# A change to a kernel

A Trainium2 kernel in Tile. Each change is traced through the code before it is run; then its result is given, and at the end why.

## The inputs

From the reference program:

~~~python
D_MODEL = 1024
BATCH = 1
SEQ = 1024
DEPTH = 2
GRID_W = 64
CTX_LEN = 256
HEAD_DIM = 64
ATT_WIDTH = D_MODEL // 2
ML_WIDTH = D_MODEL // 4
POOL_WIDTH = D_MODEL - ATT_WIDTH - ML_WIDTH
MIX_WIDTH = ATT_WIDTH + ML_WIDTH + POOL_WIDTH
ATT_HEADS = ATT_WIDTH // HEAD_DIM
ATT_KV_HEADS = ATT_HEADS // 4
KV_WIDTH = ATT_KV_HEADS * HEAD_DIM
ML_HEADS = ML_WIDTH // HEAD_DIM
POOL_WINDOWS = (2, 4, 8, 16)
POOL_GROUPS = len(POOL_WINDOWS)
POOL_GROUP_DIM = POOL_WIDTH // POOL_GROUPS
N_GATES = 4 * ML_HEADS
IN_SPLITS = (ATT_WIDTH, KV_WIDTH, KV_WIDTH, ML_WIDTH, ML_WIDTH, ML_WIDTH, ML_WIDTH, N_GATES, POOL_WIDTH)
IN_WIDTH = sum(IN_SPLITS)
IN_OFFSETS = tuple(int(o) for o in np.cumsum(IN_SPLITS)[:-1])
D_FF = -(-8 * D_MODEL // (3 * 256)) * 256
Q_BLOCK = 128
CHUNK = 128
ROPE_THETA = 10000.0
EPS = 1e-6
kernel_name = 'hymba_style_attn_mlstm_pool_prefix_dit'
F32 = jnp.float32
_drawn_inputs = setup_inputs
def setup_inputs(seed: int = 0) -> dict:
    key = jax.random.key(seed)
    ks = jax.random.split(key, 22)
    def dense(k, shape, fan_in, mult=1.0):
        return mult * jax.random.normal(k, shape, F32) * fan_in ** -0.5
    def gain(k, shape):
        return 1.0 + 0.05 * jax.random.normal(k, shape, F32)
    f_bias = jnp.linspace(3.0, 6.0, ML_HEADS, dtype=F32)
    gate_base = jnp.stack([jnp.zeros_like(f_bias), f_bias, jnp.zeros_like(f_bias), f_bias])
    b_gates = (gate_base[None] + 0.1 * jax.random.normal(ks[8], (DEPTH, 4, ML_HEADS), F32)).reshape(DEPTH, N_GATES)
    return {
        'x': jax.random.normal(ks[0], (BATCH, SEQ, D_MODEL), F32),
        'c': jax.random.normal(ks[1], (BATCH, D_MODEL), F32),
        'ctx': jax.random.normal(ks[2], (BATCH, CTX_LEN, D_MODEL), F32),
        'c_ctx': jax.random.normal(ks[3], (D_MODEL,), F32),
        'w_ada': dense(ks[4], (DEPTH, D_MODEL, 6 * D_MODEL), D_MODEL, 0.5),
        'b_ada': 0.02 * jax.random.normal(ks[5], (DEPTH, 6 * D_MODEL), F32),
        'norm_mix': gain(ks[6], (DEPTH, D_MODEL)),
        'w_in': dense(ks[7], (DEPTH, D_MODEL, IN_WIDTH), D_MODEL),
        'b_gates': b_gates,
        'q_norm': gain(ks[9], (DEPTH, HEAD_DIM)),
        'k_norm': gain(ks[10], (DEPTH, HEAD_DIM)),
        'ml_norm': gain(ks[11], (DEPTH, ML_WIDTH)),
        'pool_w': dense(ks[12], (DEPTH, POOL_GROUPS, POOL_GROUP_DIM, POOL_GROUP_DIM), POOL_GROUP_DIM),
        'pool_scale': 1.0 + 0.1 * jax.random.normal(ks[13], (DEPTH, POOL_WIDTH), F32),
        'w_out': dense(ks[14], (DEPTH, MIX_WIDTH, D_MODEL), MIX_WIDTH),
        'norm_ffn': gain(ks[15], (DEPTH, D_MODEL)),
        'w_ffn_gate': dense(ks[16], (DEPTH, D_MODEL, D_FF), D_MODEL),
        'w_ffn_up': dense(ks[17], (DEPTH, D_MODEL, D_FF), D_MODEL),
        'w_ffn_down': dense(ks[18], (DEPTH, D_FF, D_MODEL), D_FF),
        'final_norm': gain(ks[19], (D_MODEL,)),
    }
def setup_inputs(seed=0):
    import zlib
    import numpy as np
    out = dict(_drawn_inputs(seed))
    spreads = {}
    factors = {'norm_mix': 3.081, 'q_norm': 8.0, 'k_norm': 8.0, 'ml_norm': 8.0, 'pool_scale': 2.879}
    for name, (base, spread) in spreads.items():
        noise = np.random.default_rng([zlib.crc32(name.encode()), seed]).standard_normal(out[name].shape)
        drawn = base * np.exp(spread * noise) if base else spread * noise
        out[name] = __import__('jax').numpy.asarray(drawn.astype(out[name].dtype))
    for name, factor in factors.items():
        out[name] = (out[name] * factor).astype(out[name].dtype)
    return out
~~~

## The kernel

This version passes the check below. Parts that the changes do not touch are left out, as marked.

~~~python
from contextlib import ExitStack
import numpy as np
import concourse.bass as bass
import concourse.tile as tile
from concourse import mybir
from concourse._compat import with_exitstack
F32 = mybir.dt.float32
F16 = mybir.dt.float16
BF16 = mybir.dt.bfloat16
AF = mybir.ActivationFunctionType
ALU = mybir.AluOpType
AX = mybir.AxisListType
PSUM = bass.MemoryType.PSUM
DRAM = bass.MemoryType.DRAM
P = 128
# ... lines 16 to 19 left out
NK = D // P
# ... lines 21 to 29 left out
SH = 16.0
INV = 1.0 / (SW * SH)
# ... lines 32 to 61 left out
            invw[p, i] = 1.0 / w
            for j in range(8):
                edge[p, i, j] = w / min(w, j + w // 2)
                edge[p, i, 8 + j] = w / min(w, w // 2 + 8 - j)
    bd = np.zeros((P, P))
    bd[:64, :64] = 1.0 / HD
    bd[64:, 64:] = 1.0 / HD
    f = lambda a: np.ascontiguousarray(a, np.float32)
    return {"t_cs": f(cs), "t_idn": f(np.eye(P)), "t_msk": f(msk), "t_lsel": f(lsel),
            "t_rmask": f(rmask.reshape(R, 40)), "t_edge": f(edge), "t_invw": f(invw), "t_bd": f(bd)}
@with_exitstack
def hybrid_kernel(ctx: ExitStack, tc: tile.TileContext, I, out, dbg=None):
    nc = tc.nc
    V, S, G, TE, DMA = nc.vector, nc.scalar, nc.gpsimd, nc.tensor, nc.sync
    MUL, ADD, SUB, MAX, MIN = ALU.mult, ALU.add, ALU.subtract, ALU.max, ALU.min
    dbg = dbg or {}
    con = ctx.enter_context(tc.tile_pool(name="con", bufs=1))
    big = ctx.enter_context(tc.tile_pool(name="big", bufs=1))
    wk = ctx.enter_context(tc.tile_pool(name="wk", bufs=2))
    dram = ctx.enter_context(tc.tile_pool(name="dram", bufs=1, space=DRAM))
    cur = {}
    F2K = {"g": 8, "s": 6}
    PFB, PHB, PTB = 2, 3, 5
    def phase(kind):
        if "stack" in cur:
            cur["stack"].close()
        st = cur["stack"] = ExitStack()
        cur["kind"] = kind
        cur["w"] = st.enter_context(tc.tile_pool(name="ph" + kind, bufs=1))
        cur["b"] = st.enter_context(tc.tile_pool(name="psb", bufs=8 if kind == "g" else 2, space=PSUM))
        if kind == "s":
            cur["sst"] = st.enter_context(ExitStack())
            cur["s"] = cur["sst"].enter_context(tc.tile_pool(name="pss", bufs=2, space=PSUM))
    def split_banks():
        cur["sst"].close()
        cur["s"] = cur["sst"].enter_context(tc.tile_pool(name="psw", bufs=1, space=PSUM))
    ctx.callback(lambda: cur["stack"].close())
    def bank(name="bk"):
        return cur["b"].tile([P, 512], F32, tag="bk", name=name)
    def bank3(name="S"):
        return cur["s"].tile([P, 1536], F32, tag="S", name=name)
    def gbank(n, name="gb"):
        return (bank(name) if cur["kind"] == "g" else bank3(name))[:, :n]
    def pt_(shape, dt, tag, bufs=1, name=None):
        return cur["w"].tile(list(shape), dt, tag=tag, name=name or tag, bufs=bufs)
    def f2k(shape=(P, 512), dt=F32, name="f2k"):
        return pt_(shape, dt, "f2k", F2K[cur["kind"]], name)
    mm = TE.matmul
    order = mybir.DependencyInfo(mybir.DependencyClass.NoSync, mybir.DependencyReason.DATA)
    tabs = {"last": [], "pre": None, "kind": None}
    def after(i, j):
        tc.add_manual_dep(i, j.name, order, reason="table order")
    def preload():
        p = S.preload_act_table_set("natural_log_exp_and_others").ins
        for j in tabs["last"]:
            after(p, j)
        tabs.update(pre=p, last=[], kind="el")
    def act(o, i, f=AF.Copy, **kw):
        if f in (AF.Exp, AF.Ln) and tabs["kind"] != "el":
            preload()
        b = S.activation(o, i, f, **kw).ins
        if f in (AF.Exp, AF.Ln):
            after(b, tabs["pre"])
            tabs["last"] = tabs["last"][-7:] + [b]
        elif f in (AF.Tanh, AF.Silu):
            if tabs["kind"] != f:
                for j in tabs["last"]:
                    after(b, j)
                tabs.update(last=[], kind=f)
            for j in tabs["last"][-1:]:
                after(b, j)
            tabs["last"] = [b]
    def stt(o, a, s, b, o0, o1):
        V.scalar_tensor_tensor(o, a, s, b, op0=o0, op1=o1)
    def tt(o, a, b, op, e=None):
        (e or V).tensor_tensor(o, a, b, op=op)
    def dump(key, ap):
        if key in dbg:
            DMA.dma_start(out=dbg[key], in_=ap)
# ... lines 141 to 144 left out
    def chain(gen):
        prev = tabs.get("norm")
        def run():
            while prev in threads:
                yield
            yield from gen
        tabs["norm"] = spawn(run())
        return tabs["norm"]
    def pump(n=1):
        for _ in range(n):
            for g in list(threads):
                try:
                    next(g)
                except StopIteration:
                    threads.remove(g)
    def drain(g=None):
        while (g in threads) if g is not None else threads:
            if g is None:
                pump()
            else:
                try:
                    next(g)
# ... lines 167 to 169 left out
    T1 = big.tile([P, NK, 2, NTOK], F16, name="T1")
    T2 = big.tile([P, NK, 2, NTOK], F16, name="T2")
    X = big.tile([P, NK, NTOK], F32, name="X")
    xin = T1.rearrange("p k a t -> p (k a t)").bitcast(F32)
    idn = con.tile([P, P], F32, name="idn")
    def x_dma(i):
        DMA.dma_start(out=xin[:, i * D:(i + 1) * D], in_=I["x"][0, i * P:(i + 1) * P] if i < 8 else I["ctx"][0, (i - 8) * P:(i - 7) * P])
    ssx = con.tile([P, 10, 2], F32, name="ssx")
    rx = con.tile([P, 3, 10], F32, name="rx")
    def x_tile(i):
        for g in range(2):
            act(f2k((P, 512), F32, "sqx"), xin[:, i * D + g * 512:i * D + g * 512 + 512], AF.Square, accum_out=ssx[:, i, g:g + 1])
        for g in range(2):
            pb = bank("px")
            for k in range(4):
                TE.transpose(pb[:, k * P:(k + 1) * P], xin[:, i * D + (4 * g + k) * P:i * D + (4 * g + k + 1) * P], idn)
# ... lines 186 to 190 left out
    vrow = f2k((P, P), F32, "vrow")
    vrow2 = f2k((16, P), F32, "vrow2")
    vrow3 = f2k((8, P), F32, "vrow3")
    for i, nm in enumerate(("c", "c_ctx")):
        src = I[nm]
        src = src.rearrange("b (k p) -> (b k) p", p=P) if nm == "c" else src.rearrange("(k p) -> k p", p=P)
        DMA.dma_start(out=vrow2[8 * i:8 * i + 8], in_=src)
    DMA.dma_start(out=idn, in_=I["t_idn"])
    S.dma_start(out=vrow[0:96], in_=I["b_ada"].rearrange("l (j p) -> (l j) p", p=P))
    S.dma_start(out=vrow[96:112], in_=I["norm_mix"].rearrange("l (k p) -> (l k) p", p=P))
    S.dma_start(out=vrow[112:128], in_=I["norm_ffn"].rearrange("l (k p) -> (l k) p", p=P))
    for i in range(4):
        x_dma(i)
    vt = con.tile([P, 152], F32, name="vt")
    b_ada, cvec, pscale = vt[:, 0:96], vt[:, 128:144], vt[:, 144:148]
    pv = bank("pv")
    TE.transpose(pv[:, 128:144], vrow2, idn[:16, :16])
    act(vt[:, 128:144], pv[:, 128:144])
    cs_f = con.tile([P, 16], F32, name="cs_f")
    V.tensor_scalar(cs_f, cvec, -85.0, None, op0=MAX)
    act(cs_f, cs_f, AF.Exp, scale=-1.0)
    V.tensor_scalar(cs_f, cs_f, 1.0, None, op0=ADD)
    V.reciprocal(cs_f, cs_f)
    tt(cs_f, cs_f, cvec, MUL)
    csp = con.tile([P, NK, 32], F32, name="csp")
    G.memset(csp, 0.0)
    act(csp[:, :, 0:2], cs_f.rearrange("p (s k) -> p k s", k=NK))
    sel = con.tile([P, 2], F32, name="sel")
    V.tensor_copy(sel, idn[:, 0:2])
    for g in range(1, 4):
        tt(sel, sel, idn[:, 32 * g:32 * g + 2], ADD)
    nm16 = con.tile([P, 32], F32, name="nm16")
    qkg = con.tile([P, 4], F32, name="qkg")
    qn_g, kn_g = qkg[:, 0:2], qkg[:, 2:4]
    ps16 = con.tile([P, 4], F32, name="ps16")
    rq = con.tile([P, 3, 10, 8], F32, name="rq")
    def row_vectors():
        TE.transpose(pv[:, 0:128], vrow, idn)
        act(vt[:, 0:128], pv[:, 0:128])
        for l in range(DEPTH):
            for q in (1, 4):
                b1 = vt[:, l * 48 + q * 8:l * 48 + q * 8 + 8]
                V.tensor_scalar(b1, b1, 1.0, None, op0=ADD)
        act(nm16, vt[:, 96:128], scale=SH)
    ones = con.tile([P, 1], F32, name="ones")
    G.memset(ones, 1.0 / D)
    one1 = con.tile([P, 1], F32, name="one1")
    G.memset(one1, 1.0)
    one3 = con.tile([3, P], BF16, name="one3")
    G.memset(one3, 1.0)
    epsc = con.tile([P, 1], F32, name="epsc")
    G.memset(epsc, EPS)
    mpr = con.tile([1, R], F32, name="mpr")
    G.memset(mpr, 0.0)
    mtw = con.tile([1, 2, 4, 11], F32, name="mtw")
    G.memset(mtw, 0.0)
    bd = con.tile([P, P], F32, name="bd")
    id16 = con.tile([P, P], F16, name="id16")
    V.tensor_copy(id16, idn)
    idb = con.tile([P, P], BF16, name="idb")
    V.tensor_copy(idb, idn)
    mskb = con.tile([P, 2, P], BF16, name="mskb")
    lsel = con.tile([R, P], F32, name="lsel")
    rmask = con.tile([R, 40], F32, name="rmask")
    edge = con.tile([P, 2, 16], F32, name="edge")
    invw = con.tile([P, 2], F32, name="invw")
    def late_constants():
        DMA.dma_start(out=vrow3[0:4], in_=I["pool_scale"].rearrange("l (k p) -> (l k) p", p=P))
        for i, nm in enumerate(("q_norm", "k_norm")):
            for j in range(2):
                DMA.dma_start(out=vrow3[4 + 2 * i:6 + 2 * i, 64 * j:64 * j + 64], in_=I[nm])
        mskf = f2k((P, 2, P), F32, "mskf")
        DMA.dma_start(out=mskf, in_=I["t_msk"])
        V.tensor_copy(mskb, mskf)
        for t, nm in ((bd, "t_bd"), (lsel, "t_lsel"), (rmask, "t_rmask"), (edge, "t_edge"), (invw, "t_invw")):
            DMA.dma_start(out=t, in_=I[nm])
# ... lines 267 to 269 left out
    mld = dram.tile([2, NTOK, 256], F16, name="mld")
    pld = dram.tile([P, 2, 2, NTOK], F16, name="pld")
    plan = []
    def w_tile(key, src, ncol=P, nk=NK, tag=None):
        plan.append((key, src, ncol, nk, tag))
# ... lines 275 to 277 left out
    def raw_slot(key):
        return key[2] % 4 if key[2] < 36 else 2 + key[2] % 2
    def dma_ok(i, n):
        key, tag = plan[n][0], plan[n][4]
        if tag == "u":
            return u_slot() is not None
        return tag != "raw" or raw_at.get(raw_slot(key), -1) < i
    live = {"stage": 0, "pT": 0}
    def u_slot():
        return "stage" if live["stage"] < 2 else "pT" if cur["kind"] == "s" and live["pT"] < 1 else None
    def w_dma():
        i = pos["dma"]
        key, src, ncol, nk, tag = plan[i]
        if tag == "raw":
            slot = raw_slot(key)
            raw_at[slot] = i
            st = T2[:, slot].rearrange("p a t -> p (a t)").bitcast(F32)[:, :NK * P]
        elif tag == "u" and u_slot() == "pT":
            live["pT"] += 1
            u_in[key] = "pT"
            st = pt_((P, NTOK), F32, "pT", PTB, "raw")[:, :NK * P]
        else:
            live["stage"] += 1
            u_in[key] = "stage"
            st = wk.tile([P, NK, P], F32, tag="stage", name="st", bufs=2).rearrange("p k c -> p (k c)")
        sv = st[:, :nk * ncol].rearrange("p (k c) -> p k c", k=nk)
        DMA.dma_start(out=sv, in_=src.rearrange("(k p) c -> p k c", p=P))
        staged[i] = sv
        pos["dma"] += 1
    def w_split():
        i = pos["split"]
        key, src, ncol, nk, tag = plan[i]
        while pos["dma"] <= i:
# ... lines 311 to 317 left out
        if tag is None:
            hl = wk.tile([P, 2, NK, P], F16, tag="hl", name="hl", bufs=2)
        else:
            tg, bufs, n = tag
            kk = min(NK, n // (2 * P))
            hl = pt_((P, n), F16, tg, bufs, "hlr")[:, :2 * kk * P].rearrange("p (a k c) -> p a k c", a=2, k=kk)
        hv = hl.rearrange("p a k c -> p a (k c)")[:, :, :nk * ncol].rearrange("p a (k c) -> p a k c", k=nk)
        act(hv[:, 0], sv, scale=SW)
        stt(hv[:, 1], sv, SW, hv[:, 0], MUL, SUB)
        ready[i] = hv
        pos["split"] += 1
    def w_get(key, ahead=True):
        i = pos["use"]
        assert plan[i][0] == key, (plan[i][0], key)
        while pos["split"] <= i:
# ... lines 333 to 338 left out
        while pos["dma"] < min(len(plan), i + (4 if ahead else 2)) and dma_ok(i, pos["dma"]):
# ... lines 340 to 353 left out
    for l in range(DEPTH):
        ja = 16
        for n, (off, nc_) in enumerate(IN_TILES):
            w_tile(("in", l, off), I["w_in"][l][:, off:off + nc_], nc_,
                   tag=("cst", 2, 2048) if n == 2 or l and n == 1 else ("pp", 1, 2624) if l and n == 0 else None)
            if l == 0 and n > 3:
                for _ in range(3):
# ... lines 361 to 363 left out
        for key in ("woa", "wob", "woc", 0, "wod", 1):
            if key in (0, 1):
                for nm in ("gate", "up"):
                    w_tile((nm, l, key), I["w_ffn_" + nm][l][:, key * P:(key + 1) * P], tag=S_TAGS[0] if key else None)
                continue
            r = 1 if key == "woa" else 0
            for m in range(8):
                w_tile((key, l, m), I["w_out"][l][r * 512:(r + 1) * 512, m * P:(m + 1) * P], P, 4, S_TAGS[1] if key == "wod" else None)
# ... lines 372 to 383 left out
    def fm(o, w, h, t0, n, nk=NK, mid=None):
        for k in range(nk):
            if mid is not None and k == nk // 2:
                mid()
            for j, (a, b) in enumerate(TERMS):
                mm(o, w[:, a, k, :], h[:, k, b, t0:t0 + n], start=(k == 0 and j == 0), stop=(k == nk - 1 and j == 2))
    def tm(o, w, h, t0):
        for k in range(NK):
            for j, (a, b) in enumerate(TERMS):
                mm(o, h[:, k, b, t0:t0 + P], w[:, a, k, :], start=(k == 0 and j == 0), stop=(k == NK - 1 and j == 2))
    prm = [con.tile([P, 6, NK, 2], F32, name=f"prm{l}") for l in range(DEPTH)]
    def ada_a(l, js, ws):
        n = len(js) * P
        pb = bank("pada")
        for i, w in enumerate(ws):
            for k in range(NK):
                g = 32 * (k % 4)
                mm(pb[g:g + 32, i * P:(i + 1) * P], csp[:, k], w[:, k], start=(k < 4), stop=(k >= 4), skip_group_check=True)
        sa = wk.tile([P, P], F32, tag="sa", name="sa", bufs=2) if n == P else f2k((P, 2 * P), F32, "sa")
        act(sa[:, :n], pb[:, :n])
        def ada_b():
            for i, j in enumerate(js):
                mm(pb[:, 256 + 2 * i:258 + 2 * i], sa[:, i * P:(i + 1) * P], sel, start=True, stop=True)
            for i, j in enumerate(js):
                o = pb[:, 256 + 2 * i:258 + 2 * i]
                q, k = j // 8, j % 8
                bj = b_ada[:, l * 48 + j:l * 48 + j + 1]
                if q in (1, 4):
                    sc = nm16[:, (0 if q == 1 else 16) + l * 8 + k:][:, :1]
                else:
                    sc = SH if q in (0, 3) else INV
                V.tensor_scalar(prm[l][:, q, k], o, bj, sc, op0=ADD, op1=MUL)
        return ada_b
    pend = []
    def ada_fill(n=1):
        for _ in range(n):
            if pend:
                pend.pop()()
            if next_is_ada():
                _, l, j = plan[pos["use"]][0]
                pend.append(ada_a(l, [j], [w_get(("ada", l, j))]))
    def rstd(ms, n, u, r0=None):
        if r0 is None:
            r0 = f2k((P, 512), F32, "r0")
        act(r0[:, :n], ms, AF.Ln, bias=epsc)
        act(r0[:, :n], r0[:, :n], AF.Exp, scale=-0.5)
        act(u[:, :n], r0[:, :n], AF.Square)
        stt(u[:, :n], ms, EPS, u[:, :n], ADD, MUL)
# ... lines 432 to 434 left out
    class Sums:
        def __init__(self, t0, n):
            self.t0, self.n, self.acc, self.k = t0, n, [], 0
        def step(self, e=None, new=False):
            n, x = self.n, X[:, self.k, self.t0:self.t0 + self.n]
            self.k += 1
            sq = f2k((P, 512), F32, "sq")
# ... lines 442 to 447 left out
    def rms_sum(t0, n, e=None):
# ... lines 449 to 454 left out
    def rms_root(s):
        ms = bank("ms")
        nt_, na = s.n // P, len(s.acc)
        for c in range(nt_):
            for i, a in enumerate(s.acc):
                mm(ms[:, c:c + 1], a[:, c * P:(c + 1) * P], ones, start=(i == 0), stop=(i == na - 1))
        rr = wk.tile([P, 2, 4], F32, tag="rr", name="rr", bufs=2)
        rstd(ms[:, :nt_], nt_, rr[:, 1], rr[:, 0])
        return ms, rr
    def rms_spread(s, ms, rr):
        for c in range(s.n // P):
            mm(ms[:, c * P:(c + 1) * P], rr[:, 0, c:c + 1].to_broadcast([P, P]), idn, start=True, stop=True)
# ... lines 467 to 470 left out
    def norm_k(l, q, h, t0, n, k, r, pool=False, mix=False):
        s = 1 if t0 >= T else 0
        t = f2k((P, 512), F32, "t")
        stt(t[:, :n], X[:, k, t0:t0 + n], prm[l][:, q + 1, k, s:s + 1], r[:, :n], MUL, MUL)
        if pool:
            G.tensor_scalar(t[:, :n], t[:, :n], prm[l][:, q, k, s:s + 1], 1.0, op0=ADD, op1=MUL)
            act(h[:, k, 0, t0:t0 + n], t[:, :n])
            tt(h[:, k, 1, t0:t0 + n], t[:, :n], h[:, k, 0, t0:t0 + n], SUB, G)
            return
        if mix:
            act(t[:, :n], t[:, :n], AF.Identity, bias=prm[l][:, q, k, s:s + 1])
            act(h[:, k, 0, t0:t0 + n], t[:, :n])
            tt(h[:, k, 1, t0:t0 + n], t[:, :n], h[:, k, 0, t0:t0 + n], SUB, G)
            return
        act(h[:, k, 0, t0:t0 + n], t[:, :n], AF.Identity, bias=prm[l][:, q, k, s:s + 1])
        stt(h[:, k, 1, t0:t0 + n], t[:, :n], prm[l][:, q, k, s:s + 1], h[:, k, 0, t0:t0 + n], ADD, SUB)
    def norm(l, q, h, t0, n, sums, wait=1):
        for _ in range(wait):
            yield
        mr = rms_root(sums)
        for _ in range(2 if q else 0):
# ... lines 492 to 499 left out
    def spill(l, t0, n):
        if not (l == DEPTH - 1 and t0 >= T):
            DMA.dma_start(out=xs[:, :, t0:t0 + n], in_=X[:, :, t0:t0 + n])
    def row_root(ss, u):
        stt(ss[:, 2:3], ss[:, 0:1], 1.0, ss[:, 1:2], MUL, ADD)
        V.tensor_scalar(ss[:, 2:3], ss[:, 2:3], 1.0 / D, None, op0=MUL)
        return rstd(ss[:, 2:3], 1, u[:, 0:1], u[:, 1:2])
    def final(t0, n):
        def rows(i):
            pbs = [bank("pout") for _ in range(2)]
            ss = wk.tile([P, 8], F32, tag="rr", name="ss", bufs=2)
            for g, pb in enumerate(pbs):
                for k in range(4):
                    TE.transpose(pb[:, k * P:(k + 1) * P], X[:, 4 * g + k, t0 + i * P:t0 + (i + 1) * P], idn)
                act(f2k((P, 512), F32, "sqf"), pb, AF.Square, accum_out=ss[:, g:g + 1])
            return pbs, ss
        def store(i, pbs, ss):
            r = row_root(ss, ss[:, 4:6])
            ob = wk.tile([P, D], F32, tag="stage", name="ob", bufs=2)
            for g, pb in enumerate(pbs):
                o = slice(512 * g, 512 * g + 512)
                stt(ob[:, o], pb, r, fnr[0][:, o], MUL, MUL)
            DMA.dma_start(out=out[0, t0 + i * P:t0 + (i + 1) * P], in_=ob)
# ... lines 523 to 532 left out
    def x_root(b):
        t0, n = BLOCKS[b]
        c, nt_ = slice(t0 // P, (t0 + n) // P), n // P
        stt(rx[:, 0, c], ssx[:, c, 0], 1.0, ssx[:, c, 1], MUL, ADD)
        V.tensor_scalar(rx[:, 0, c], rx[:, 0, c], 1.0 / D, None, op0=MUL)
        rstd(rx[:, 0, c], nt_, rx[:, 1, c], rx[:, 2, c])
    def x_spread(b):
        t0, n = BLOCKS[b]
        ms, r = bank("ms"), f2k((P, 512), F32, "rs")
        for c in range(n // P):
            mm(ms[:, c * P:(c + 1) * P], rx[:, 2, t0 // P + c:t0 // P + c + 1].to_broadcast([P, P]), idn, start=True, stop=True)
# ... lines 544 to 547 left out
    def ada_dma(j, slot):
        o = T2f[:, slot * 1024:(slot + 1) * 1024].rearrange("p (k c) -> p k c", k=NK)
        DMA.dma_start(out=o, in_=I["w_ada"][0][:, j * P:(j + 1) * P].rearrange("(k p) c -> p k c", p=P))
# ... lines 551 to 575 left out
    def first_k(k, b):
        for i in range(3):
            if k == 0:
                pf0[i][b] = bank("pf0")
            for j, (a, c) in enumerate(TERMS):
                mm(pf0[i][b], wf[i][:, a, k, :], T1[:, k, c, b * 512:b * 512 + 512], start=(k == 0 and j == 0),
                   stop=(k == NK - 1 and j == 2))
    for st in range(NK + 7):
# ... lines 584 to 594 left out
        if ab is not None:
# ... lines 596 to 614 left out
    pv = bank("pv")
    TE.transpose(pv[:, 144:152], vrow3, idn[:8, :8])
    act(vt[:, 144:152], pv[:, 144:152])
    act(qkg[:, 0:2], vt[:, 148:150], scale=16 * INV)
    act(qkg[:, 2:4], vt[:, 150:152], scale=INV)
    act(ps16, pscale, scale=SH)
    pv = None
    nx = {}
    for l in range(DEPTH):
# ... lines 624 to 629 left out
        Xf16 = X.rearrange("p k t -> p (k t)").bitcast(F16)
# ... lines 631 to 644 left out
        for g in range(4):
            DMA.dma_start(out=pw[64 * (g % 2):64 * (g % 2) + 64, g // 2, 64 * (g % 2):64 * (g % 2) + 64], in_=I["pool_w"][l, g])
        bg = pt_([P, 16], F32, "bg")
        DMA.dma_start(out=bg, in_=I["b_gates"][l].partition_broadcast(P))
        def gemm_tm(off, ntile, consume):
            w = w_get(("in", l, off))
            for c0 in range(0, ntile, 4):
                m = min(4, ntile - c0)
                pb = bank("ptm")
# ... lines 654 to 669 left out
            def f(c0, m, pb):
                vf = f2k((P, 512), F32, "vf")
                act(vf[:, :m * P], pb, scale=1.0 / SW)
                hi = vau[:, c0:c0 + m, 0, 2 * ch:2 * ch + 2, 0:64]
                vv = vf[:, :m * P].rearrange("p (c h e) -> p c h e", c=m, h=2)
                act(hi, vv)
                tt(vau[:, c0:c0 + m, 1, 2 * ch:2 * ch + 2, 0:64], vv, hi, SUB)
# ... lines 677 to 682 left out
            def f(t0, n, pb):
                hi = dst[:, pair, 0, t0:t0 + n]
                act(hi, pb, scale=scale)
                stt(dst[:, pair, 1, t0:t0 + n], pb, scale, hi, MUL, SUB)
# ... lines 687 to 766 left out
        def ml_states():
            Cst = [None, None]
            units = [(j, d) for j in range(9) for d in range(2)]
# ... lines 770 to 813 left out
        def ml_chunk(c, z):
# ... lines 815 to 865 left out
            def intra(d):
# ... lines 867 to 879 left out
                stt(dn, num[:, :, 64], -1.0, dn, MUL, MAX)
# ... lines 881 to 898 left out
            act(s4[:, 1], s4[:, 0], AF.Ln, bias=epsc, scale=1.0 / HD)
            act(s4[:, 1], s4[:, 1], AF.Exp, scale=-0.5)
# ... lines 901 to 910 left out
            oh = pt_((P, 2, 256), F16, "kho", 4, "oh")
            act(oh[:, 0], hv)
            tt(oh[:, 1], hv, oh[:, 0], SUB)
            for a in range(2):
                DMA.dma_start(out=mld[a, cs_], in_=oh[:, a])
        def c_qk(gain, put):
            def thread(t0, n, q, sq):
                yield
                yield
                ms = bank("msq")
                mm(ms[:, :n], bd, sq[:, :n], start=True, stop=True)
# ... lines 922 to 930 left out
                hl = sq.bitcast(F16).rearrange("p (a t) -> p a t", a=2)
                act(hl[:, 0, :n], q[:, :n])
                tt(hl[:, 1, :n], q[:, :n], hl[:, 0, :n], SUB)
                put(t0, n, hl)
            def f(t0, n, pb):
                q = f2k((P, 512), F32, "q")
                sq = f2k((P, 512), F32, "sqq")
                act(q[:, :n], pb, scale=gain)
                act(sq[:, :n], pb, AF.Square, scale=INV)
                g = thread(t0, n, q, sq)
                next(g)
                spawn(g)
            return f
        def c_q(m):
            def thread(t0, n, q, sq):
                yield
                yield
                ms = bank("msq")
                nt_ = n // P
                for c in range(nt_):
                    mm(ms[:, 2 * c:2 * c + 2], sq[:, c * P:(c + 1) * P], bd[:, 0:P:64], start=True, stop=True)
# ... lines 952 to 959 left out
                hl = sq.bitcast(F16).rearrange("p (a t) -> p a t", a=2)
                act(hl[:, 0, :n], q[:, :n])
                tt(hl[:, 1, :n], q[:, :n], hl[:, 0, :n], SUB)
                put_q(m)(t0, n, hl)
            def f(t0, n, pb):
                q = f2k((P, 512), F32, "q")
                sq = f2k((P, 512), F32, "sqq")
                act(q[:, :n], pb, scale=qn_g[:, l:l + 1])
                act(sq[:, :n], pb, AF.Square, scale=INV)
                g = thread(t0, n, q, sq)
                next(g)
                spawn(g)
# ... lines 972 to 977 left out
        def put_k(t0, n, hl):
            for kv in range(2):
                for a in range(2):
                    for b in range(2):
                        DMA.dma_start(out=qkv[64 * b:64 * b + 64, 4 + kv, a, t0:t0 + n], in_=hl[64 * kv:64 * kv + 64, a, :n])
        def put_q(m):
            def f(t0, n, hl):
                for j in range(2):
                    for a in range(2):
                        DMA.dma_start(out=qkv[64 * a:64 * a + 64, m, j, t0:t0 + n], in_=hl[64 * j:64 * j + 64, a, :n])
# ... lines 988 to 998 left out
        def pool_tile(i, u):
            S2, S4, S8, S16 = (1, 0), (1, 1), (2, 2), (4, 4)
            for (t0, n) in blks:
# ... lines 1002 to 1019 left out
                p = f2k((P, 512), F32, "pm")
# ... lines 1021 to 1028 left out
                for g in ([0] if fin[0] is fin[1] else range(2)):
                    ps = slice(0, P) if fin[0] is fin[1] else slice(64 * g, 64 * g + 64)
                    stt(p[ps, :n], fin[g][ps, 8:8 + n], invw[ps, i:i + 1], ub[ps, 8:8 + n], MUL, SUB)
                yield
                pb = bank("ppool")
                mm(pb[:, :n], pw[:, i], p[:, :n], start=True, stop=True)
                sc = ps16[:, l * 2 + i:l * 2 + i + 1]
                ph = f2k((P, 2, 512), F16, "ph")
                act(ph[:, 0, :n], pb[:, :n], scale=sc)
                stt(ph[:, 1, :n], pb[:, :n], sc, ph[:, 0, :n], MUL, SUB)
                DMA.dma_start(out=pld[:, i, :, t0:t0 + n], in_=ph[:, :, :n])
                yield
        fst = [c_ml(kml, 0, INV * SH / 8), c_ml(kml, 1, INV * SH / 8), c_ml(qml, 0, INV * 4)]
        if l:
            wf = [w_get(("in", l, off), off != O_MQ) for off in FIRST]
        held = []
        for (t0, n) in BLOCKS:
            if t0 in nx:
                drain(nx.pop(t0))
            for r in range(3):
# ... lines 1049 to 1052 left out
                else:
                    pb = bank("pfm")
# ... lines 1055 to 1060 left out
            while held and t0 > 0:
# ... lines 1062 to 1066 left out
        pb = bank("pmg")
        for c in range(10):
            tm(pb[:, c * 16:(c + 1) * 16], w, h1, c * P)
        gs = f2k((P, 10, 16), F32, "gs")
        act(gs, pb[:, :160].rearrange("p (c g) -> p c g", g=16), scale=INV)
        drain()
        spawn(ml_gates(gs))
        G.memset(vau[:, :, 0, :, 64:65], SH)
# ... lines 1075 to 1080 left out
        mlg = f2k((P, 256), F32, "mlg")
        DMA.dma_start(out=mlg, in_=I["ml_norm"][l].partition_broadcast(P))
        V.tensor_scalar(mlg, mlg, SH / 2, None, op0=MUL)
        def c_mo(ch):
            def f(c0, m, pb):
                o = f2k((P, 4, P), F32, "mo")[:, :m]
                act(o, pb.rearrange("p (c e) -> p c e", e=P), AF.Tanh, scale=INV / 2)
                stt(o, o, 1.0, mlg[:, ch * P:(ch + 1) * P].unsqueeze(1).to_broadcast([P, m, P]), ADD, MUL)
                DMA.dma_start(out=sgd[:, c0:c0 + m, ch * P:(ch + 1) * P], in_=o)
# ... lines 1090 to 1094 left out
        for i in range(2):
            DMA.dma_start(out=cst[i], in_=I["t_cs"][:, i])
# ... lines 1097 to 1100 left out
        def pool_gemm(i):
            u = pool_u()
            def c_pp(t0, n, pb):
                o = pcol(t0)
                act(u[:, o:o + n], pb, scale=INV)
            gemm_fm(O_PP + i * P, blks, c_pp)
            g = pool_tile(i, u)
            next(g)
# ... lines 1109 to 1116 left out
        while next_is_ada() or pend:
# ... lines 1118 to 1121 left out
        for a in range(2):
            DMA.dma_start_transpose(out=mixT[:, 4:6, a, :NTq], in_=mld[a, :NTq])
        for a in range(2):
            DMA.dma_start(out=mixT[:, 6:8, a, :NTq], in_=pld[:, :, a, :NTq])
        for m in range(0, 8, 2):
            DMA.dma_start(out=X[:, m:m + 2, :NTq], in_=xs[:, m:m + 2, :NTq])
        class Unit:
            def __init__(self, i, qt, hs, qs):
                self.i, self.qt, self.hs, self.qs = i, qt, hs, qs
                self.nk, self.k0 = (NTOK, 0) if qt < 8 else (TC, T)
                self.n = self.nk * len(hs)
            def front(self):
                qt, nk, k0, n = self.qt, self.nk, self.k0, self.n
                Sp = bank3("Sp")
                for e, h in enumerate(self.hs):
                    ql = qkv[:, h // 2, h % 2, qt * P:(qt + 1) * P]
                    for a in range(2):
                        for b0 in range(0, nk, 512):
                            m = min(512, nk - b0)
                            mm(Sp[:, e * nk + b0:e * nk + b0 + m], ql, qkv[:, 4 + h // 4, a, k0 + b0:k0 + b0 + m],
                               start=(a == 0), stop=(a == 1), skip_group_check=True)
                ne = len(self.hs)
                mx = pt_((P, 4), F32, "mx", 3)
                r = V.tensor_reduce(mx[:, :ne], Sp[:, :n].rearrange("p (e k) -> p e k", e=ne), axis=AX.X, op=MAX)
                if "mx" in tabs:
                    after(r.ins, tabs["mx"])
                h0 = self.hs[0]
                if ne == 1:
                    tabs["mx"] = V.tensor_scalar(mx[:, :1], mx[:, :1], rq[:, 1, qt, h0:h0 + 1], LN4096, op0=MUL, op1=ADD).ins
                else:
                    tt(mx[:, :ne], mx[:, :ne], rq[:, 1, qt, h0:h0 + ne], MUL)
                    tabs["mx"] = V.tensor_scalar(mx[:, :ne], mx[:, :ne], LN4096, None, op0=ADD).ins
                self.pf = pt_((P, NTOK), F32, "pf", PFB)
                for e, h in enumerate(self.hs):
                    act(self.pf[:, e * nk:(e + 1) * nk], Sp[:, e * nk:(e + 1) * nk], AF.Exp, bias=mx[:, e:e + 1],
                        scale=rq[:, 0, qt, h:h + 1],
                        accum_out=self.qs[1][:, h:h + 1])
            def split(self):
                i, n, pf = self.i, self.n, self.pf
                hl = pt_((P, 2, NTOK), F16, "phl", PHB)
                if i % 8 == 0:
                    V.tensor_copy(hl[:, 0, :n], pf[:, :n])
                else:
                    act(hl[:, 0, :n], pf[:, :n])
                tt(hl[:, 1, :n], pf[:, :n], hl[:, 0, :n], SUB, G)
                self.pT = pt_((P, 2, 10, P), F16, "pT", PTB)
                if n == NTOK:
                    DMA.dma_start_transpose(out=self.pT.rearrange("p a k c -> p (a k) c"), in_=hl.rearrange("p a t -> p (a t)"))
                else:
                    for a in range(2):
                        DMA.dma_start_transpose(out=self.pT[:, a, :n // P], in_=hl[:, a, :n])
            def back(self):
                if self.hs[0] == 0:
                    self.qs[0] = bank("pv")
                nkt = self.nk // P
                for e, h in enumerate(self.hs):
                    kv = h // 4
                    for kt in range(nkt):
                        for j, (a, b) in enumerate(TERMS):
                            mm(self.qs[0][:, h * 64:h * 64 + 64], self.pT[:, a, e * nkt + kt],
                               qkv[:, 6, b, self.k0 + kt * P:self.k0 + (kt + 1) * P][:, kv * 64:kv * 64 + 64],
                               start=(kt == 0 and j == 0), stop=(kt == nkt - 1 and j == 2))
        def att_finish(qt, pv_, sums):
            V.reciprocal(sums, sums)
            o = f2k((P, 8, 64), F32, "ao")
            tt(o, pv_.rearrange("p (h e) -> p h e", h=8), sums.unsqueeze(2).to_broadcast([P, 8, 64]), MUL)
            oh = f2k((P, 4, 2, P), F16, "aoh")
            ov = o.rearrange("p (k x) e -> p k (x e)", x=2)
            act(oh[:, :, 0], ov)
            tt(oh[:, :, 1], ov, oh[:, :, 0], SUB)
            DMA.dma_start_transpose(out=mixT[:, 0:4, :, qt * P:(qt + 1) * P].rearrange("p k a t -> p (k a) t"),
                                    in_=oh.rearrange("p k a c -> p (k a c)"))
        def wout(w, k0, m, t0, n, pb):
            for k in range(4):
                for j, (a, b) in enumerate(TERMS):
                    mm(pb, w[:, a, k, :], mixT[:, k0 + k, b, t0:t0 + n], start=(k == 0 and j == 0), stop=(k == 3 and j == 2))
            s = 1 if t0 >= T else 0
            xv = X[:, m, t0:t0 + n]
            stt(xv, pb, prm[l][:, 2, m, s:s + 1], xv, MUL, ADD)
        def fills():
            ctx_ = [] if last else [(T, TC)]
            sums = {}
            for key, k0, bl, qt in (("woa", 4, blks, -1), ("wob", 0, ctx_ + [(0, 512)], 3), ("woc", 0, [(512, 256)], 5)):
                if k0 == 0:
                    for t0, n in bl:
                        sums[t0] = Sums(t0, n)
                for m in range(8):
                    while done[0] < qt:
                        yield 0
                    w = w_get((key, l, m))
                    for (t0, n) in bl:
                        if k0 == 0 and m:
                            sums[t0].step(G)
                        wout(w, k0, m, t0, n, bank("pwo")[:, :n])
                        yield n / 200
                w = None
                if k0 == 0:
                    for t0, n in bl:
                        nt[t0] = chain(norm(l, 3, h2, t0, n, sums[t0].step(V)))
                        del sums[t0]
                if key == "wob":
                    dump(f"mix{l}", mixT)
        def first_ffn():
            while now[0] < nu or any(g in threads for g in nt.values()):
                yield 0
            f0.update(wg=w_get(("gate", l, 0)), wu=w_get(("up", l, 0)), Sg=bank3("Sg"), Su=bank3("Su"))
            for t0, n in blks[2:] + [(0, 512)]:
                for w, S_ in ((f0["wg"], f0["Sg"]), (f0["wu"], f0["Su"])):
                    yield from fm_steps(S_[:, t0:t0 + n], w, h2, t0, n)
        def fm_steps(o, w, h, t0, n):
            for k in range(NK):
                for j, (a, b) in enumerate(TERMS):
                    mm(o, w[:, a, k, :], h[:, k, b, t0:t0 + n], start=(k == 0 and j == 0), stop=(k == NK - 1 and j == 2),
# ... lines 1235 to 1238 left out
        units = []
        for qt in range(8):
            qs = [None, pt_((P, 8), F32, "sums", 3)]
            units += [Unit(len(units) + h, qt, [h], qs) for h in range(8)]
            if qt < 2 and not last:
                qs = [None, pt_((P, 8), F32, "sums", 3)]
                units += [Unit(len(units) + g, 8 + qt, list(range(4 * g, 4 * g + 4)), qs) for g in range(2)]
        done = [-1]
        nt = {}
        fill = fills()
        nu = len(units)
        budget = 0.0
        fill_ffn = first_ffn()
        def pace(part):
            return (1.1 if part < 0.9 else 2.5) if last else 0.8 if part < 0.2 else 1.5
        for i in range(nu + 5):
            now[0] = i
            if i < nu:
                units[i].front()
            if 1 <= i <= nu:
                units[i - 1].split()
            if i >= 3:
                budget = min(budget + pace(i / nu), 3.0)
                if budget > 0:
                    c = next(fill, None)
                    if c is None:
                        c = next(fill_ffn, 0)
                    budget -= c
            if i >= 5:
                u = units[i - 5]
                u.back()
                if u.hs[-1] == 7:
                    att_finish(u.qt, *u.qs)
                    if u.qt < 8:
                        done[0] = u.qt
                units[i - 5] = u = None
            pump()
        for _ in fill:
            pass
        units = fill = None
        now[0] = nu
        for _ in fill_ffn:
            pump()
        fill_ffn = None
        def wod():
            sums = Sums(768, 256)
            for m in range(8):
                w = w_get(("wod", l, m))
                wout(w, 0, m, 768, 256, bank("pwod")[:, :256])
                pump()
                if m:
                    sums.step(G)
            nt[768] = chain(norm(l, 3, h2, 768, 256, sums.step(V)))
        H0, H1 = slice(0, 512), slice(512, T)
        OPS = ("B11", "B21", "B22", "T1", "T2", "T3", "T4")
        BOF = {"1": "B11", "2": "B21", "3": "B22", "4": "T4", "5": "T1", "6": "T2", "7": "T3"}
        T2v = T2.rearrange("p k a t -> p (k a t)")
        scv = T2v[:, 16384:20480].bitcast(F32).rearrange("p (i t) -> p i t", i=4)
        tpc = {}
        has_ctx = not last
        def split2(dst, src, e):
            act(dst[:, 0], src)
            tt(dst[:, 1], src, dst[:, 0], SUB, e)
# ... lines 1302 to 1312 left out
        def h_ops():
            sl = [pt_((P, 2, 2, 512), F16, "phl", PHB, "tq") for _ in range(PHB)]
            sl += [pt_((P, 2, 2, 512), F16, "pT", PTB, "tq") for _ in range(6 - PHB)]
            pcs = [s[:, i] for s in sl for i in range(2)]
            for z, op in enumerate(("T1", "T2", "T3")):
                tpc[op] = pcs[4 * z:4 * z + 4]
            for k in range(4):
                r12, r11, r22 = (f2k((P, 512), F32, "rb") for _ in range(3))
                for r, kk, c, e in ((r12, k, H1, G), (r11, k, H0, V), (r22, 4 + k, H1, G)):
                    tt(r, h2[:, kk, 0, c], h2[:, kk, 1, c], ADD, e)
                tt(r11, r12, r11, SUB)
                tt(r12, r22, r12, SUB)
                tt(r22, r22, r11, SUB)
                tt(scv[:, k], scv[:, k], r22, SUB)
# ... lines 1327 to 1333 left out
        sgs = [pt_((P, NTOK), F32, "pf", PFB, "sg") for _ in range(2)]
        pre = [bank("Sg1"), bank("Su1")]
        for k in range(4):
            tt(scv[:, k], h2[:, 4 + k, 0, H0], h2[:, 4 + k, 1, H0], ADD, G)
        for t0 in (512, 768):
            drain(nt[t0])
            for w, S_ in ((f0["wg"], f0["Sg"]), (f0["wu"], f0["Su"])):
                for _ in fm_steps(S_[:, t0:t0 + 256], w, h2, t0, 256):
                    pass
                pump(2)
        sg, Sg, Su = sgs[0], f0.pop("Sg"), f0.pop("Su")
        f0.clear()
        act(sg[:, :NTq], Sg[:, :NTq], AF.Silu, scale=INV)
        stt(sg[:, :NTq], Su[:, :NTq], 1.0 / SW, sg[:, :NTq], MUL, MUL)
        spawn(h_ops())
        for w, S_ in zip(wt, pre):
            for _ in fm_steps(S_, w, h2, 0, 512):
                pump()
        act(sgs[1][:, H0], pre[0], AF.Silu, scale=INV)
        stt(sgs[1][:, H0], pre[1], 1.0 / SW, sgs[1][:, H0], MUL, MUL)
        pre = None
        sg, Sg, Su = sgs[1], bank3("Sg"), bank3("Su")
# ... lines 1356 to 1361 left out
        act(sg[:, 512:NTq], Sg[:, 512:NTq], AF.Silu, scale=INV)
        stt(sg[:, 512:NTq], Su[:, 512:NTq], 1.0 / SW, sg[:, 512:NTq], MUL, MUL)
# ... lines 1364 to 1366 left out
        def t_ops(p, which):
# ... lines 1368 to 1372 left out
            elif which == "C12":
                tt(p11, p12, p11, SUB)
                tt(p12, p22, p12, SUB)
                tt(p22, p22, p11, SUB)
# ... lines 1377 to 1379 left out
            else:
                split2(a_op(p, "B21"), p21, G)
                tt(p21, p21, p22, SUB)
# ... lines 1383 to 1388 left out
        hlt = [wk.tile([P, 2048], F16, tag="hl", name="hlp", bufs=2) for _ in range(2)]
# ... lines 1390 to 1418 left out
        def make_sum():
            i, s = sum_list.pop(0)
            t = f2k((P, 512), F32, "ws")[:, :kh(i) * P].rearrange("p (k c) -> p k c", c=P)
            sums[i, s] = t
            live_s[0] += 1
            if s == "S3":
                tt(t, a_blk(i, 0, 0), a_blk(i, 1, 0), SUB, G)
# ... lines 1426 to 1429 left out
            elif s == "S2":
                tt(t, sums[i, "S1"], a_blk(i, 0, 0), SUB, G)
                used(i, 0)
            else:
                tt(t, a_blk(i, 0, 1), sums[i, "S2"], SUB, G)
# ... lines 1435 to 1471 left out
        for n, (i, s) in enumerate(steps):
# ... lines 1473 to 1477 left out
        def find(n):
            for d in range(0, 8, n):
                s = (next_slot[0] + d) % 8 // n * n
                if all(x is None for x in ring[s:s + n]):
                    return s
            return None
        def piece_ahead():
# ... lines 1485 to 1489 left out
            if s is None:
# ... lines 1491 to 1498 left out
            else:
                k = kh(i)
                if p[0] == "S":
                    while (i, p) not in sums:
# ... lines 1503 to 1514 left out
            act(o[:, 0], src, scale=SW)
            stt(o[:, 1], src, SW, o[:, 0], MUL, SUB)
# ... lines 1517 to 1522 left out
            elif p[0] == "S":
# ... lines 1524 to 1527 left out
        def feed():
            while pos["dma"] < len(plan) and plan[pos["dma"]][4] == "u" and dma_ok(0, pos["dma"]):
                w_dma()
        def prepare():
            feed()
            while piece_ahead():
# ... lines 1534 to 1536 left out
        def piece(i, p):
            while (i, p) not in made:
# ... lines 1539 to 1694 left out
        for bi, (t0, n) in enumerate([(0, 512), (512, 256), (768, 256)] if last else blks):
# ... lines 1696 to 1754 left out
~~~

## The check

Each version is built for the chip and then run in the instruction-level simulator with its race detector on. The run must end, and the outputs must be finite and agree with the reference within bounds. A version can fail by a data race, a semaphore race, a deadlock, NaN or inf, wrong values, a read of memory that it has not written, or a refusal by the build. The simulator fills memory that was never written with NaN and refuses most reads of bytes that still belong to an earlier tile. Tile gives a tile its slot at its first write; tiles of one tag take their slots in the order in which the code first writes them, while other ready work may be reordered; a deadlock over slots is found when the kernel is built.

## Change 1, to the kernel above

~~~diff
--- before.py
+++ after.py
@@ -72,7 +72,26 @@
 @with_exitstack
 def hybrid_kernel(ctx: ExitStack, tc: tile.TileContext, I, out, dbg=None):
     nc = tc.nc
-    V, S, G, TE, DMA = nc.vector, nc.scalar, nc.gpsimd, nc.tensor, nc.sync
+    order = mybir.DependencyInfo(mybir.DependencyClass.NoSync, mybir.DependencyReason.DATA)
+    row = {"on": False}
+    class InRow:
+        def __init__(self, e, key):
+            self.e, self.key = e, key
+        def __getattr__(self, name):
+            f = getattr(self.e, name)
+            def call(*a, **k):
+                b = f(*a, **k)
+                if row["on"]:
+                    if self.key in row:
+                        tc.add_manual_dep(b.ins, row[self.key].name, order, reason="written order")
+                    row[self.key] = b.ins
+                return b
+            return call
+    def in_row(on):
+        row.clear()
+        row["on"] = on
+    V, S, G, TE = (InRow(e, k) for k, e in enumerate((nc.vector, nc.scalar, nc.gpsimd, nc.tensor)))
+    DMA = nc.sync
     MUL, ADD, SUB, MAX, MIN = ALU.mult, ALU.add, ALU.subtract, ALU.max, ALU.min
     dbg = dbg or {}
     con = ctx.enter_context(tc.tile_pool(name="con", bufs=1))
@@ -107,7 +126,6 @@
     def f2k(shape=(P, 512), dt=F32, name="f2k"):
         return pt_(shape, dt, "f2k", F2K[cur["kind"]], name)
     mm = TE.matmul
-    order = mybir.DependencyInfo(mybir.DependencyClass.NoSync, mybir.DependencyReason.DATA)
     tabs = {"last": [], "pre": None, "kind": None}
     def after(i, j):
         tc.add_manual_dep(i, j.name, order, reason="table order")
@@ -1132,7 +1150,7 @@
                 self.n = self.nk * len(hs)
             def front(self):
                 qt, nk, k0, n = self.qt, self.nk, self.k0, self.n
-                Sp = bank3("Sp")
+                Sp = self.Sp = bank3("Sp")
                 for e, h in enumerate(self.hs):
                     ql = qkv[:, h // 2, h % 2, qt * P:(qt + 1) * P]
                     for a in range(2):
@@ -1151,7 +1169,11 @@
                 else:
                     tt(mx[:, :ne], mx[:, :ne], rq[:, 1, qt, h0:h0 + ne], MUL)
                     tabs["mx"] = V.tensor_scalar(mx[:, :ne], mx[:, :ne], LN4096, None, op0=ADD).ins
+                self.mx = mx
+            def exps(self):
+                nk, qt, mx, Sp = self.nk, self.qt, self.mx, self.Sp
                 self.pf = pt_((P, NTOK), F32, "pf", PFB)
+                self.mx = self.Sp = None
                 for e, h in enumerate(self.hs):
                     act(self.pf[:, e * nk:(e + 1) * nk], Sp[:, e * nk:(e + 1) * nk], AF.Exp, bias=mx[:, e:e + 1],
                         scale=rq[:, 0, qt, h:h + 1],
@@ -1159,10 +1181,7 @@
             def split(self):
                 i, n, pf = self.i, self.n, self.pf
                 hl = pt_((P, 2, NTOK), F16, "phl", PHB)
-                if i % 8 == 0:
-                    V.tensor_copy(hl[:, 0, :n], pf[:, :n])
-                else:
-                    act(hl[:, 0, :n], pf[:, :n])
+                act(hl[:, 0, :n], pf[:, :n])
                 tt(hl[:, 1, :n], pf[:, :n], hl[:, 0, :n], SUB, G)
                 self.pT = pt_((P, 2, 10, P), F16, "pT", PTB)
                 if n == NTOK:
@@ -1198,6 +1217,7 @@
             s = 1 if t0 >= T else 0
             xv = X[:, m, t0:t0 + n]
             stt(xv, pb, prm[l][:, 2, m, s:s + 1], xv, MUL, ADD)
+            yield n / 200
         def fills():
             ctx_ = [] if last else [(T, TC)]
             sums = {}
@@ -1212,8 +1232,7 @@
                     for (t0, n) in bl:
                         if k0 == 0 and m:
                             sums[t0].step(G)
-                        wout(w, k0, m, t0, n, bank("pwo")[:, :n])
-                        yield n / 200
+                        yield from wout(w, k0, m, t0, n, bank("pwo")[:, :n])
                 w = None
                 if k0 == 0:
                     for t0, n in bl:
@@ -1251,19 +1270,15 @@
         fill_ffn = first_ffn()
         def pace(part):
             return (1.1 if part < 0.9 else 2.5) if last else 0.8 if part < 0.2 else 1.5
+        in_row(True)
         for i in range(nu + 5):
             now[0] = i
             if i < nu:
                 units[i].front()
             if 1 <= i <= nu:
                 units[i - 1].split()
-            if i >= 3:
-                budget = min(budget + pace(i / nu), 3.0)
-                if budget > 0:
-                    c = next(fill, None)
-                    if c is None:
-                        c = next(fill_ffn, 0)
-                    budget -= c
+            if i < nu:
+                units[i].exps()
             if i >= 5:
                 u = units[i - 5]
                 u.back()
@@ -1272,7 +1287,17 @@
                     if u.qt < 8:
                         done[0] = u.qt
                 units[i - 5] = u = None
+            if i >= 3:
+                budget = min(budget + pace(i / nu), 3.0)
+                while budget > 0:
+                    c = next(fill, None)
+                    if c is None:
+                        c = next(fill_ffn, 0)
+                    if not c:
+                        break
+                    budget -= c
             pump()
+        in_row(False)
         for _ in fill:
             pass
         units = fill = None
@@ -1284,7 +1309,8 @@
             sums = Sums(768, 256)
             for m in range(8):
                 w = w_get(("wod", l, m))
-                wout(w, 0, m, 768, 256, bank("pwod")[:, :256])
+                for _ in wout(w, 0, m, 768, 256, bank("pwod")[:, :256]):
+                    pass
                 pump()
                 if m:
                     sums.step(G)
~~~

### Trace

1. The diff, hunk by hunk.
 - `InRow` wraps V, S, G and TE. While `row["on"]` holds, each instruction gets a NoSync edge to the previous one written on its engine. DMA stays bare.
 - `order` moves up to the wrapper.
 - `front` keeps `self.Sp` and `self.mx`. The Exp calls move to `exps` (tags S with 2 slots, mx 3, pf 2).
 - `split` always casts on ScalarE (phl, 3).
 - `wout` becomes a generator that yields after its `stt`; `fills` uses `yield from` (tag bk, 2 slots).
 - The loop now runs front(i), split(i-1), exps(i), back(i-5), fill, pump, with `in_row(True)` around it. The fill may take several steps.
 - `wod` exhausts the generator.

2. Names and the wrapper. The generator yields four objects with keys 0 to 3, and `V, S, G, TE` unpacks four. `(e or V)` works because `InRow` defines no `__bool__`, so it is true. `.ins` is already taken from `S.activation`, `V.tensor_reduce` and the table preload. `order` exists before both of its uses. This place closes.

3. Moved reads in a unit. Does `exps` read `self.mx` and `self.Sp` before they are set? front(i) sets both in the same iteration before exps(i), and exps then clears them. split(i-1) reads `self.pf`, set by exps(i-1) one trip earlier; at i=0 the test `1 <= i` skips it. At i=nu, split(nu-1) still runs and no exps does. This closes. ScalarE casting F32 to F16 in SBUF is what `act(hl[:, 0, :n], pf[:, :n])` did for seven units of eight.

4. What the row does to slots. Every data edge points backward in written order. With four engines held to that order, a first write that needs a slot can proceed only if the old tile's accesses on the same engine, and whatever they need, are not written after it. So each tag's live count in written order must fit its slots. Previously, other ready work could pass a blocked first write.

5. Attention tags, counted.
 - pf: split(i-1) reads the old tile before exps(i) writes, so 2 suffice.
 - S: front(i) and exps(i) fall in one trip, so 2 suffice.
 - pT: at split(i-1), tiles i-5 to i-1 are live, since back(i-5) comes later. That is five, and `PTB` is 5.
 - sums, layer 0: units 0-7 are qt 0, 8-9 ctx, 10-17 qt 1. At i=10, qt 0 (finished at i=12), ctx and qt 1 make three, and the tag has 3.

 All close.

6. Could raw weights take a sixth pT? `u_slot` allows one for tag "u". The plan puts eight "wod" tiles and the second gate/up pair after gate/up 0, and `w_get` looks 4 ahead. `first_ffn` starts only when `now[0]` reaches nu, so no "u" tile is reached from its gets. This closes.

7. Bank tag bk: `psb` has `bufs=8 if kind == "g" else 2`, and the PV matmuls, output projection and norms of this loop share those two. `back` takes one as "pv" at head 0 and writes it on later trips until `att_finish`, so it stays live for eight trips. `wout` takes "pwo", whose last access is the `stt` before the new yield. The suspended frame still names it, but releases depend on accessors, so by access the bank is done. That alone closes.

8. Is a third bank ever live at a fill step? `norm` does `mr = rms_root(sums)`, which takes `ms = bank("ms")` and writes it with matmuls. It then meets `for _ in range(2 if q else 0):`, whose body is in lines 492 to 499, left out. `fills` calls `norm(l, 3, ...)`, so q=3. In a generator whose loop above reads `yield`, these two trips serve to suspend. `rms_spread(s, ms, rr)` later writes the same `ms` by TE. So `ms` is live across pumps, with a TE write still to come.

9. Does the fill write a bank in that window? Layer 0 has nu = 8*8 + 2*2 = 68. "woa" costs 8 * 1280/200 = 51.2. Pace 0.8 from i=3 to 13 gives 8.8, and the rest at 1.5 takes about 28 trips, to i of about 42. qt 3 (units 28-35) finishes at i=40, so "wob" starts at once. It costs 8 * (256+512)/200 = 30.7, about 20 trips, to i of about 62. qt 5 (units 44-51) finished at i=56, so "woc" follows without waiting for `done`. Each "woc" step costs 1.28 against pace 1.5, so every trip has a step, for eight steps. The chained norms start at those pumps.

10. The trips by hand. At the pump of i=63, `rms_root` writes ms while pv of qt 6 (units 52-59) is live: two banks. At i=64, back(59) and `att_finish` end that pv; the fill's pwo takes its slot and finishes. At i=65, back(60) first writes the pv of qt 7, so ms and pv fill both slots. The fill then writes pwo matmuls, before pump reaches `rms_spread`. This pwo needs ms or pv released. ms needs the `rms_spread` matmuls, written later on TE, hence behind pwo by the row edge. pv needs back(61) to back(67), also later on TE. Neither slot can come free.

11. Does an exact phase matter? pv is absent at a fill step only on the trip of an `att_finish`. A window of two fill steps therefore contains one with pv live.

12. Did the earlier version have the same count? Yes, in written order, but its TE instructions had no row edges between them. A blocked pwo let the ready `rms_spread` matmuls go first, and ms came free. The added edges remove that.

13. Remaining places. `done[0]` is set before the fill of the same trip, but `att_finish`'s transpose into `mixT` is already traced, so Tile orders the reads. The fill's `while` breaks on c = 0, so it ends. NoSync edges only add order. Races and wrong values show no source here.

14. Weighing: the slot cycle on bk is met when the kernel is scheduled, before any value exists. It depends on the left-out loop body suspending while ms is held. The forecast is a deadlock found at the build.

Verdict before the run: it deadlocks (chance of passing: 24 in 100).

### Result

The version deadlocked.

~~~text
DeadlockException: Deadlock detected!
Tile pwo_9767 (needed by I-9768, InstMatmult from kernel.py::83) is waiting for a slot of tag 'bk' of pool 'psb' (bufs=2); all of that tag's slots are held by ms_9625, pv_9728.
Tile st_9834 (needed by I-9835, InstDMACopy from kernel.py::322) is waiting for a slot of tag 'stage' of pool 'wk' (bufs=2); all of that tag's slots are held by st_9692, st_9762.
If the tiles on a line above must be live at the same time, raise bufs= for their tag or give some of them another tag.
  line 1776, in kernel: with _tile.TileContext(nc) as tc:
~~~

## Trying a fix

Steps 8 to 12 found this. `pwo_9767` is the projection's bank, `ms_9625` the norm's between `rms_root` and `rms_spread`, `pv_9728` the new query tile's; both of `bufs=2` are held. The line with `st_9834` likely follows from it. `rms_spread` needs its own bank, so that the root's bank frees early.

~~~diff
--- before.py
+++ after.py
@@ -481,4 +481,5 @@
         return ms, rr
     def rms_spread(s, ms, rr):
+        ms = bank("ms")
         for c in range(s.n // P):
             mm(ms[:, c * P:(c + 1) * P], rr[:, 0, c:c + 1].to_broadcast([P, P]), idn, start=True, stop=True)
~~~

The root's bank now ends with `rstd`, in the pump that writes it, and the spread's bank is likely copied out in its own pump. In written order that leaves `pv` plus one short-lived bank, two in all, and the row edges stay. Risks: left-out lines that read the spread's bank over later pumps, a spread elsewhere that finds no free bank, or another tag, such as `f2k`, whose overflow the first fault hid. Chance of passing: 66 in 100.

The patched version passed the check.

The run confirms that a bank of the spread's own removes the slot cycle; the patch cures the fault, though the patched version was not run on a chip. The row edges and the rest of the change stay. It gives up the reuse of the root's bank, so every call of `rms_spread` now asks for another slot. That the spread's bank is copied out in its own pump was a guess at left-out lines, which the pass bears out only indirectly.

## Why change 1 failed

The code gives the rule: the edges that `InRow` adds through `tc.add_manual_dep(...)` hold each engine to written order. When every slot of a tag can be freed only by instructions behind the waiting one, none comes free. Before the change, ready norm and attention matmuls could pass a blocked one; that freedom protected the same `bank` calls.

On a chip. The build stops while the instructions are being ordered, so no program exists and nothing reaches a chip.

The trace in hindsight. Steps 8 to 10 decided it. The message, with the pass of the patched version, bears out what step 8 inferred from a left-out loop body: the norm's bank was held from root to spread across trips. The trips i=63 to 65 remain an estimate; the ids fit a projection on a head-0 trip, as step 10 has it.

Step 7, "so it stays live for eight trips", is false for the context units: their four-head groups make it two trips. Step 11, "pv is absent at a fill step only on the trip of an `att_finish`", is false: at i=3 the fill runs before any `back`. Step 4, "each tag's live count in written order must fit its slots", is too strict: an access written later can still free a slot if nothing holds it behind the waiting write, as when a bare DMA makes that write. None of these matters near the failure. Step 6 leaned on the left-out `S_TAGS`.

To carry over. When a change forces each engine into written order, count for each pool tag, at every first write, the tiles that only instructions held behind that write can release, on its own engine or through a dependency, tiles of suspended generators included. If these tiles fill all of `bufs`, the write never gets a slot.
